# Hand-over from routing to the expert loop: split first weight refill, later overflow slot table, new waits on the SP and Pool queues

A Trainium2 kernel in raw Bass, reviewed for correctness before it was run.

## The reference

~~~python
import math
import jax, jax.numpy as jnp
from jax import lax
import numpy as np
D_MODEL = 1024
BATCH = 1
SEQ = 512
DEPTH = 1
D_ATTN = 512
HEAD_DIM = 64
N_ATTN_HEADS = D_ATTN // HEAD_DIM
D_CONV = D_MODEL - D_ATTN
N_CONV_GROUPS = D_CONV // 64
CONV_WIDTH = 3
Q_BLOCK = 128
D_IN_PROJ = 3 * D_ATTN + 3 * D_CONV
N_GROUPS = 4
EXPERTS_PER_GROUP = 8
N_EXPERTS = N_GROUPS * EXPERTS_PER_GROUP
TOP_K_IN_GROUP = 2
D_EXPERT = 256
DEEPNORM_ALPHA = (2.0 * DEPTH) ** 0.25
DEEPNORM_BETA = (8.0 * DEPTH) ** -0.25
N_ADA = 6
LN_EPS = 1e-5
kernel_name = "hybrid_stickbreak_shortconv_hmoe_deepnorm_adaln"
def _layer_norm(x, g, b):
    xf = x.astype(jnp.float32)
    mu = jnp.mean(xf, axis=-1, keepdims=True)
    var = jnp.mean(jnp.square(xf - mu), axis=-1, keepdims=True)
    y = (xf - mu) * lax.rsqrt(var + LN_EPS)
    return (y * g.astype(jnp.float32) + b.astype(jnp.float32)).astype(x.dtype)
def _stick_breaking_attention(q, k, v):
    seq = q.shape[2]
    scale = HEAD_DIM ** -0.5
    outs = []
    for blk in range(seq // Q_BLOCK):
        start = blk * Q_BLOCK
        end = start + Q_BLOCK
        qb = q[:, :, start:end].astype(jnp.float32)
        kb = k[:, :, :end].astype(jnp.float32)
        vb = v[:, :, :end]
        z = jnp.einsum('bhqd,bhkd->bhqk', qb, kb) * scale
        t_pos = start + jnp.arange(Q_BLOCK)
        s_pos = jnp.arange(end)
        causal = s_pos[None, :] < t_pos[:, None]
        log_stay = jnp.where(causal, jax.nn.log_sigmoid(-z), 0.0)
        log_stay_after = lax.cumsum(log_stay, axis=3, reverse=True) - log_stay
        a = jnp.where(causal, jnp.exp(jax.nn.log_sigmoid(z) + log_stay_after), 0.0)
        outs.append(jnp.einsum('bhqk,bhkd->bhqd', a.astype(vb.dtype), vb))
    return jnp.concatenate(outs, axis=2)
def _causal_depthwise_conv(u, w):
    seq = u.shape[1]
    up = jnp.pad(u, ((0, 0), (CONV_WIDTH - 1, 0), (0, 0)))
    return sum(w[kk][None, None, :] * up[:, kk:kk + seq] for kk in range(CONV_WIDTH))
def _hierarchical_moe(h, w_rg, b_rg, w_re, b_re, w_gate, w_up, w_down):
    t = h.shape[0]
    hf = h.astype(jnp.float32)
    group_logits = hf @ w_rg.astype(jnp.float32) + b_rg.astype(jnp.float32)
    group_probs = jax.nn.softmax(group_logits, axis=-1)
    g_prob, g_idx = lax.top_k(group_probs, 1)
    exp_logits = (hf @ w_re.astype(jnp.float32) + b_re.astype(jnp.float32))
    exp_logits = exp_logits.reshape(t, N_GROUPS, EXPERTS_PER_GROUP)
    sel_logits = jnp.take_along_axis(exp_logits, g_idx[:, :, None], axis=1)[:, 0]
    sel_probs = jax.nn.softmax(sel_logits, axis=-1)
    top_p, top_i = lax.top_k(sel_probs, TOP_K_IN_GROUP)
    top_w = top_p / jnp.sum(top_p, axis=-1, keepdims=True) * g_prob
    in_group = jnp.sum(jax.nn.one_hot(top_i, EXPERTS_PER_GROUP, dtype=jnp.float32)
                       * top_w[:, :, None], axis=1)
    combine = jax.nn.one_hot(g_idx[:, 0], N_GROUPS, dtype=jnp.float32)[:, :, None] \
        * in_group[:, None, :]
    combine = combine.astype(h.dtype)
    w_gate = w_gate.reshape(N_GROUPS, EXPERTS_PER_GROUP, D_MODEL, D_EXPERT)
    w_up = w_up.reshape(N_GROUPS, EXPERTS_PER_GROUP, D_MODEL, D_EXPERT)
    w_down = w_down.reshape(N_GROUPS, EXPERTS_PER_GROUP, D_EXPERT, D_MODEL)
    y = jnp.zeros_like(h)
    for g in range(N_GROUPS):
        hid = jax.nn.silu(jnp.einsum('td,edf->tef', h, w_gate[g])) \
            * jnp.einsum('td,edf->tef', h, w_up[g])
        y = y + jnp.einsum('tef,te,efd->td', hid, combine[:, g], w_down[g])
    return y
def setup_inputs(seed: int = 0) -> dict:
    key = jax.random.key(seed)
    ks = jax.random.split(key, 20)
    f32 = jnp.float32
    d = D_MODEL
    x = jax.random.normal(ks[0], (BATCH, SEQ, d), f32)
    c = jax.random.normal(ks[1], (BATCH, d), f32)
    w_ada = jax.random.normal(ks[2], (DEPTH, d, N_ADA * d), f32) * (0.1 * d ** -0.5)
    ada_noise = 0.01 * jax.random.normal(ks[3], (DEPTH, N_ADA, d), f32)
    gate_bias = jnp.array([0.0, 0.0, 1.0, 0.0, 0.0, 1.0], f32)[None, :, None]
    b_ada = (ada_noise + gate_bias).reshape(DEPTH, N_ADA * d)
    w_in = jax.random.normal(ks[4], (DEPTH, d, D_IN_PROJ), f32) * d ** -0.5
    conv_w = jax.random.normal(ks[5], (DEPTH, CONV_WIDTH, D_CONV), f32) * CONV_WIDTH ** -0.5
    w_out = jax.random.normal(ks[6], (DEPTH, d, d), f32) * (d ** -0.5 * DEEPNORM_BETA)
    ln1_g = 1.0 + 0.01 * jax.random.normal(ks[7], (DEPTH, d), f32)
    ln1_b = 0.01 * jax.random.normal(ks[8], (DEPTH, d), f32)
    w_router_group = jax.random.normal(ks[9], (DEPTH, d, N_GROUPS), f32) * d ** -0.5
    b_router_group = 0.01 * jax.random.normal(ks[10], (DEPTH, N_GROUPS), f32)
    w_router_expert = jax.random.normal(ks[11], (DEPTH, d, N_EXPERTS), f32) * d ** -0.5
    b_router_expert = 0.01 * jax.random.normal(ks[12], (DEPTH, N_EXPERTS), f32)
    w_gate = jax.random.normal(ks[13], (DEPTH, N_EXPERTS, d, D_EXPERT), f32) * d ** -0.5
    w_up = jax.random.normal(ks[14], (DEPTH, N_EXPERTS, d, D_EXPERT), f32) * d ** -0.5
    w_down = jax.random.normal(ks[15], (DEPTH, N_EXPERTS, D_EXPERT, d), f32) \
        * (D_EXPERT ** -0.5 * DEEPNORM_BETA)
    ln2_g = 1.0 + 0.01 * jax.random.normal(ks[16], (DEPTH, d), f32)
    ln2_b = 0.01 * jax.random.normal(ks[17], (DEPTH, d), f32)
    return {"x": x, "c": c, "w_ada": w_ada, "b_ada": b_ada, "w_in": w_in,
            "conv_w": conv_w, "w_out": w_out, "ln1_g": ln1_g, "ln1_b": ln1_b,
            "w_router_group": w_router_group, "b_router_group": b_router_group,
            "w_router_expert": w_router_expert, "b_router_expert": b_router_expert,
            "w_gate": w_gate, "w_up": w_up, "w_down": w_down,
            "ln2_g": ln2_g, "ln2_b": ln2_b}
def reference(x, c, w_ada, b_ada, w_in, conv_w, w_out, ln1_g, ln1_b,
              w_router_group, b_router_group, w_router_expert, b_router_expert,
              w_gate, w_up, w_down, ln2_g, ln2_b):
    bsz, seq, d = x.shape
    for l in range(DEPTH):
        ada = (jax.nn.silu(c) @ w_ada[l] + b_ada[l]).reshape(bsz, N_ADA, d)
        shift1, scale1, gate1, shift2, scale2, gate2 = [ada[:, i][:, None, :] for i in range(N_ADA)]
        h = x * (1.0 + scale1) + shift1
        proj = h @ w_in[l]
        q, k, v, cb, cc, cx = jnp.split(
            proj, np.cumsum([D_ATTN, D_ATTN, D_ATTN, D_CONV, D_CONV]).tolist(), axis=-1)
        to_heads = lambda t: t.reshape(bsz, seq, N_ATTN_HEADS, HEAD_DIM).transpose(0, 2, 1, 3)
        attn = _stick_breaking_attention(to_heads(q), to_heads(k), to_heads(v))
        attn = attn.transpose(0, 2, 1, 3).reshape(bsz, seq, D_ATTN)
        conv = cb * _causal_depthwise_conv(cc * cx, conv_w[l])
        mix = jnp.concatenate([attn, conv], axis=-1) @ w_out[l]
        x = _layer_norm(DEEPNORM_ALPHA * x + gate1 * mix, ln1_g[l], ln1_b[l])
        h2 = (x * (1.0 + scale2) + shift2).reshape(bsz * seq, d)
        moe = _hierarchical_moe(h2, w_router_group[l], b_router_group[l],
                                w_router_expert[l], b_router_expert[l],
                                w_gate[l], w_up[l], w_down[l]).reshape(bsz, seq, d)
        x = _layer_norm(DEEPNORM_ALPHA * x + gate2 * moe, ln2_g[l], ln2_b[l])
    return x
_drawn_inputs = setup_inputs
def setup_inputs(seed=0):
    import zlib
    import numpy as np
    out = dict(_drawn_inputs(seed))
    spreads = {}
    factors = {'ln1_g': 4.21,
     'ln1_b': 4.394,
     'b_router_group': 8.0,
     'b_router_expert': 7.73,
     'ln2_g': 5.714,
     'ln2_b': 5.744}
    for name, (base, spread) in spreads.items():
        noise = np.random.default_rng([zlib.crc32(name.encode()), seed]).standard_normal(out[name].shape)
        drawn = base * np.exp(spread * noise) if base else spread * noise
        out[name] = __import__('jax').numpy.asarray(drawn.astype(out[name].dtype))
    for name, factor in factors.items():
        out[name] = (out[name] * factor).astype(out[name].dtype)
    return out
~~~

## The kernel before

This version passed the check below.

Parts that the change does not touch are left out, as marked.

~~~python
from contextlib import ExitStack
import concourse.bass as bass
from concourse import mybir
F32 = mybir.dt.float32
BF16 = mybir.dt.bfloat16
I32 = mybir.dt.int32
U32 = mybir.dt.uint32
ALU = mybir.AluOpType
ACT = mybir.ActivationFunctionType
AX = mybir.AxisListType.X
P = 128
D = 1024
T = 512
KC = D // P
TC = T // P
DA = 512
HD = 64
NH = DA // HD
NF = DA // P
CONV_W = 3
NG, EPG = 4, 8
NE = NG * EPG
FE = 256
NADA = 6
EPS = 1e-5
ALPHA = 2.0 ** 0.25
BIG = 1e30
GPAD = 8
NR = GPAD + NE
SLOTS = 64
HALF = NE // 2
NPAIR = NE // 2
NOVB = 16
NOVP = NOVB // 2
NCOL = NPAIR + NOVP
RING = 3
LAST0 = (NPAIR + RING - 1) // RING
SKIP = 4096
CW = 256
W_BUFS, ADA_BUFS = 2, 3
NADACH = NADA * D // CW
ADA1 = 2 * D // CW
COLS = [(0, 2), (2, 2), (4, 2), (6, 2)]
GRP = 6
Q, K_, V_, CB, CC, CX = (n * DA // CW for n in range(6))
W_ORDER = [K_ + 1, V_, V_ + 1, CC, CX, CB, CC + 1, CX + 1, CB + 1]
TURNS = "WW" + 9 * "A" + "W" + 3 * "A" + "W" + 3 * "A" + 2 * "W" + "A" + 3 * "W"
# ... lines 48 to 50 left out
SEQ = stage_order()
assert len(SEQ) == len(W_ORDER) + NADACH - ADA1
CONV_OUT = [(kind, f) for g in range(2) for kind in ("cc", "cx", "cb") for f in (2 * g, 2 * g + 1)]
NOWHERE = 1024
OVT = 256
QROW = {3: 0, 2: 512, 0: 896, 1: 1024}
KROW = {0: 0, 1: 512, 3: 896, 2: 1024}
ZW = 1280
NPH = NH // 2
def layer_kernel(nc, x, c, w_ada, b_ada, w_in, conv_w, w_out, ln1_g, ln1_b, w_router_group,
# ... lines 61 to 63 left out
    with ctx:
# ... lines 65 to 67 left out
        def sem(name):
            return ctx.enter_context(nc.semaphore(name))
        KB = 1024
        EXP_B = 24 * KB
# ... lines 72 to 148 left out
        def rtm(name, shape, dt=F32):
# ... lines 150 to 152 left out
            o = rt[0]
            rt[0] += n * (2 if dt == BF16 else 4)
            assert rt[0] <= REST + 28 * KB
            return at(name, shape, o, dt)
# ... lines 157 to 160 left out
        not_g = rtm("not_g", [P, TC, NG])
        t32 = rtm("t32", [P, TC, NE])
        oh = rtm("oh", [P, 2, TC, NE])
        rowhot = rtm("rowhot", [P, 8, P], BF16)
        oh_t = at("oh_t", [P, 2, TC, NE], rt[0] - 2 * 8 * P)
        colhot = rtm("colhot", [P, 8, 3, NPAIR], BF16)
        colhot_ov = rtm("colhot_ov", [P, 8, 3, NOVP], BF16)
        mb = rtm("mb", [P, TC, NE], BF16)
        cum = [rtm(f"cum{n}", [P, 16 + NE]) for n in range(2)]
        g4 = rtm("g4", [P, 2, TC, NG])
        sc = rtm("sc", [P, 20, 2, TC])
        ps = ctx.enter_context(nc.psum_tensor("ps", [P, 8, 512], F32))
        flat = ps.rearrange("p b n -> p (b n)")
        h2_dram = nc.dram_tensor("h2_dram", [T, D], F32, kind="Internal").ap()
        y_dram = nc.dram_tensor("y_dram", [2 * T, D], F32, kind="Internal").ap()
        ld_c, ld_b24, ld_cw, ld_br1, ld_g1, ld_b1, ld_wr, ld_br, ld_wo, ld_g2 = (
            sem(n) for n in ("ld_c", "ld_b24", "ld_cw", "ld_br1", "ld_g1", "ld_b1", "ld_wr", "ld_br", "ld_wo", "ld_g2"))
        ld_w = [sem(f"ld_w{n}") for n in range(W_BUFS)]
        ld_ada_rest = [sem(f"ld_ada_rest{n}") for n in range(ADA_BUFS)]
        ld_ada = [[sem(f"ld_ada{c}{h}") for h in range(2)] for c in range(len(COLS))]
        ld_x, ld_first = ([sem(f"{n}{c}") for c in range(len(COLS))] for n in ("ld_x", "ld_first"))
        ld_gu = [[sem(f"ld_gu{u}{e}") for e in range(2)] for u in range(RING)]
        ld_dn = [[sem(f"ld_dn{u}{e}") for e in range(2)] for u in range(RING)]
        ld_y = [[sem(f"ld_y{i}{k}") for k in range(2)] for i in range(TC)]
        st_h2 = [sem(f"st_h2{n}") for n in range(2)]
        gathered = [sem(f"gathered{u}") for u in range(RING)]
        ov_gathered, xg_clear = sem("ov_gathered"), sem("xg_clear")
        scattered = [sem(f"scattered{u}") for u in range(RING)]
        ov_ld = sem("ov_ld")
        st_out = sem("st_out")
        fills, consts = sem("fills"), sem("consts")
        exp_c, cs_ready = sem("exp_c"), sem("cs_ready")
        ada_done, cols_done = sem("ada_done"), sem("cols_done")
        cw_done, cw_ev = sem("cw_done"), sem("cw_ev")
        xt_done, xt_ev, ht_done = sem("xt_done"), sem("xt_ev"), sem("ht_done")
        proj_done, proj_ev = sem("proj_done"), sem("proj_ev")
        conv_done, conv_ev = sem("conv_done"), sem("conv_ev")
        z_done, stay_done, take_done = sem("z_done"), sem("stay_done"), sem("take_done")
        stay_masked, take_masked, scan_done = sem("stay_masked"), sem("take_masked"), sem("scan_done")
        prob_done, probt_done, probt_ev = sem("prob_done"), sem("probt_done"), sem("probt_ev")
        av_done, av_ev = sem("av_done"), sem("av_ev")
        row_done, row_ev, rows_ready, scaled = sem("row_done"), sem("row_ev"), sem("rows_ready"), sem("scaled")
        out_done, mixg_done, var_done, rstd_done = sem("out_done"), sem("mixg_done"), sem("var_done"), sem("rstd_done")
        h2_done, h2t_done, h2t_ev, logit_done = sem("h2_done"), sem("h2t_done"), sem("h2t_ev"), sem("logit_done")
        gsub_done, gexp_done, esub_done, eexp_done = sem("gsub_done"), sem("gexp_done"), sem("esub_done"), sem("eexp_done")
        mb_done, pos_done, hot_done, tab_done, slots_ready = (
            sem("mb_done"), sem("pos_done"), sem("hot_done"), sem("tab_done"), sem("slots_ready"))
        flag_ready = sem("flag_ready")
        pads = sem("pads")
        shift_done, normed = sem("shift_done"), sem("normed")
        x1_done, pool_did, dve_did = sem("x1_done"), sem("pool_did"), sem("dve_did")
        xe_done, xe_ev, gu_done, silu_done, hid_done = (
            sem("xe_done"), sem("xe_ev"), sem("gu_done"), sem("silu_done"), sem("hid_done"))
        tr_done, tr_ev, dn_done, y_ev = sem("tr_done"), sem("tr_ev"), sem("dn_done"), sem("y_ev")
        xe_half, xe_half_ev = sem("xe_half"), sem("xe_half_ev")
        diag_done, summed = sem("diag_done"), sem("summed")
        centred, divided, fin_done = sem("centred"), sem("divided"), [sem(f"fin_done{i}") for i in range(TC)]
        def wait(eng, s, n):
            if not isinstance(n, int) or n > 0:
                eng.wait_ge(s, n)
        def w_cols(i):
            return slice(i * CW, (i + 1) * CW)
        def acc_of(i):
            return acc_rows[:, w_cols(i - ADA1)]
        def conv_before(kind, f):
            return CONV_OUT.index((kind, f)) + 1
        ROW_BANK = (0, 1, 2, 3, 0, 1, 6, 7)
        PROJ_USED = [8, 12, 16]
# ... lines 229 to 255 left out
        def _(sp):
# ... lines 257 to 260 left out
            def load_cols(c):
                k, m = COLS[c]
                rows = w_ada[0].rearrange("(p k) n -> p k n", k=KC)
                for half in range(2):
                    ks = slice(half * KC // 2, (half + 1) * KC // 2)
                    for s in range(2):
                        sp.dma_start(ada_in[c][:, ks, s], rows[:, ks, s * D + k * P:s * D + (k + m) * P]
                                     ).then_inc(ld_ada[c][half], 16)
            def load_first(c):
                k, m = COLS[c]
# ... lines 271 to 284 left out
            for what in SEQ:
                kind, i = what
                buf, ld, before_it = stage_of(what)
                if before_it > 0:
                    released(sp, ("w", W_ORDER[w_at[what] - W_BUFS]) if kind == "w" else ("ada", i - ADA_BUFS))
                elif kind == "w":
                    sp.wait_ge(ada_done, 1)
                elif i - ADA1 < 2:
                    sp.wait_ge(ada_done, 2)
                src = w_ada[0].rearrange("(p k) n -> p k n", k=KC) if kind == "ada" else \
                    w_in[0].rearrange("(k p) n -> p k n", p=P)
                sp.dma_start(buf[:], src[:, :, w_cols(i)]).then_inc(ld, 16)
            sp.wait_ge(ada_done, len(COLS) + NADACH - ADA1 - 1)
            sp.dma_start(w_r[:, :, 0:NG], w_router_group[0].rearrange("(p k) g -> p k g", k=KC)).then_inc(ld_wr, 16)
# ... lines 299 to 301 left out
            sp.dma_start(wo[:], w_out[0].rearrange("(k p) n -> p k n", p=P)).then_inc(ld_wo, 16)
            def load_gu(u, e, ex):
                for g, w in enumerate((w_gate, w_up)):
                    src = w[0, bass.ds(ex, 1)].rearrange("o (p k) f -> p (o k) f", k=KC)
                    sp.dma_start(w_gu[u][e][:, g], src).then_inc(ld_gu[u][e], 16)
            def load_dn(u, e, ex):
                src = w_down[0, bass.ds(ex, 1)].rearrange("o (a p) n -> p (o a) n", p=P)
                sp.dma_start(w_dn[u][e][:], src).then_inc(ld_dn[u][e], 16)
            sp.wait_ge(row_done, 6)
            sp.wait_ge(ada_done, len(COLS) + NADACH - ADA1)
            for j in range(RING):
                if j == 1:
                    sp.wait_ge(av_done, NH // 2)
                    sp.wait_ge(conv_ev, len(CONV_OUT))
                if j == 2:
                    sp.wait_ge(out_done, 2 * TC)
                for e in range(2):
                    if (j, e) == (2, 1):
                        sp.wait_ge(logit_done, TC)
                    load_gu(j, e, j + e * HALF)
                    if (j, e) == (2, 1):
                        for n in range(2):
                            sp.wait_ge(st_h2[n], 32)
                    if (j, e) != (0, 1):
                        load_dn(j, e, j + e * HALF)
            sp.wait_ge(row_done, 8)
            load_dn(0, 1, HALF)
            def refill(i, u, first=False):
                j3 = RING * i - RING + u
                sp.wait_ge(gu_done, 2 * j3 + 1)
                load_gu(u, 0, RING * i + u)
                if not first:
                    sp.wait_ge(dn_done, 2 * j3)
                    load_dn((u - 1) % RING, 1, RING * i + u - 1 + HALF)
                sp.wait_ge(gu_done, 2 * j3 + 2)
                load_gu(u, 1, RING * i + u + HALF)
                sp.wait_ge(dn_done, 2 * j3 + 1)
                load_dn(u, 0, RING * i + u)
            for u in range(RING):
                refill(1, u, first=u == 0)
            with sp.Fori(2, NPAIR // RING) as i:
                for u in range(RING):
                    refill(i, u)
            refill(NPAIR // RING, 0)
            sp.wait_ge(dn_done, NE - 2 * RING)
            load_dn(0, 1, NPAIR - 1 + HALF)
            sp.wait_ge(flag_ready, 1)
            more = sp.value_load(flag[0:1, 0:1], min_val=0, max_val=NOVB)
            with sp.If(more > 0):
                with sp.Fori(0, NOVP) as j:
                    sp.wait_ge(dn_done, NE + 2 * j)
                    for e in range(2):
                        ex = sp.value_load(blk_exp[0:1, bass.ds(j + e * NOVP, 1)], min_val=0, max_val=NE - 1)
                        for g, w in enumerate((w_gate, w_up)):
                            sp.dma_start(w_gu[0][e][:, g], w[0, bass.ds(ex, 1)].rearrange("o (p k) f -> p (o k) f", k=KC)
                                         ).then_inc(ov_ld, 16)
                        sp.dma_start(w_dn[0][e][:], w_down[0, bass.ds(ex, 1)].rearrange("o (a p) n -> p (o a) n", p=P)
                                     ).then_inc(ov_ld, 16)
                sp.wait_ge(scattered[0], 16 * (LAST0 + NOVP))
            sp.wait_ge(dn_done, NE - 3)
            sp.dma_start(g2r[:], ln2_g[0].partition_broadcast(P)).then_inc(ld_g2, 16)
# ... lines 363 to 381 left out
        def _(pool):
# ... lines 383 to 392 left out
            g.iota(highv[:], [[0, 2], [2 * P, TC]], base=0, channel_multiplier=0, allow_small_or_imprecise_dtypes=True)
            pool.wait_ge(fills, 5)
            g.affine_select(out=ident[:], in_=ident[:], compare_op=ALU.not_equal, fill=1.0, base=0,
                            pattern=[[-1, P]], channel_multiplier=1).then_inc(consts, 1)
            g.affine_select(out=before[:], in_=ones_b[:], compare_op=ALU.is_gt, fill=0.0, base=0,
                            pattern=[[1, P]], channel_multiplier=-1)
            g.memset(block_end[:], 0.0).then_inc(consts, 1)
            pool.wait_ge(consts, 2)
            for i in range(TC):
                end = QROW[i] + (i + 1) * P
                g.memset(block_end[:, end - 1:end], 1.0).then_inc(consts, 1)
            pool.wait_ge(ada_done, len(COLS))
            for n in range(2):
                g.memset(stay[n][:, ZW:ZW + 1], 1.0).then_inc(consts, 1)
# ... lines 407 to 413 left out
            for h in range(NH):
                pool.wait_ge(stay_done, h + 1)
                mask(stay[h % 2], 1.0, stay_masked)
                pool.wait_ge(take_done, h + 1)
                mask(prob[h % 2], 0.0, take_masked)
            pool.wait_ge(rows_ready, 1)
            g.tensor_scalar(g1r[:], g1r[:], ALPHA, None, ALU.mult).then_inc(scaled, 1)
            g.tensor_scalar(b1r[:], b1r[:], ALPHA, None, ALU.mult).then_inc(scaled, 1)
            def inv_std(n):
                pool.wait_ge(var_done, n + 1)
                g.tensor_tensor(rstd[:, n:n + 1], var_e[:, n:n + 1], mh[:], ALU.pow).then_inc(rstd_done, 1)
            def x1_rows(i):
                pool.wait_ge(scaled, 2)
                pool.wait_ge(normed, i + 1)
                g.tensor_tensor(xs[:, i], xs[:, i], g1r[:], ALU.mult).then_inc(pool_did, 1)
                pool.wait_ge(pool_did, i + 1)
                g.tensor_tensor(xs[:, i], xs[:, i], b1r[:], ALU.add).then_inc(x1_done, 1)
            def gather(j, buf, sem_done):
                g.indirect_dma_start(out=buf[:], out_offset=None, in_=h2_dram,
                                     in_offset=bass.IndirectOffsetOnAxis(ap=slot_tok[:, j:j + 1], axis=0),
                                     bounds_check=T - 1, oob_is_err=False).then_inc(sem_done, 16)
            def scatter(j, buf, sem_done):
                g.indirect_dma_start(out=y_dram, out_offset=bass.IndirectOffsetOnAxis(ap=slot_row[:, j:j + 1], axis=0),
                                     in_=buf[:], in_offset=None,
                                     bounds_check=2 * T - 1, oob_is_err=False).then_inc(sem_done, 16)
            def inv_std_shift(n):
                inv_std(n)
                pool.wait_ge(rstd_done, n + 1)
                g.tensor_tensor(shift_n[:, n:n + 1], neg_mean[:, n:n + 1], rstd[:, n:n + 1], ALU.mult).then_inc(shift_done, 1)
            for i in range(TC):
                inv_std_shift(i)
                if i < TC - 1:
                    x1_rows(i)
            pool.wait_ge(out_done, 2 * TC)
            g.memset(xg[0][:], 0.0).then_inc(xg_clear, 1)
            pool.wait_ge(mixg_done, 2 * TC)
            g.memset(xg[1][:], 0.0).then_inc(xg_clear, 1)
            pool.wait_ge(slots_ready, 1)
            for n in range(2):
                pool.wait_ge(st_h2[n], 32)
            for j in range(RING):
                if j == 2:
                    x1_rows(TC - 1)
                    pool.wait_ge(x1_done, TC)
                    g.memset(xg[2][:], 0.0).then_inc(xg_clear, 1)
                pool.wait_ge(xg_clear, j + 1)
                gather(j, xg[j], gathered[j])
            for j in range(NPAIR):
                u = j % RING
                if j + RING < NPAIR:
                    pool.wait_ge(xe_done, j + 1)
                    gather(j + RING, xg[u], gathered[u])
                pool.wait_ge(y_ev, 2 * j + 2)
                scatter(j, ysb[u], scattered[u])
            pool.wait_ge(flag_ready, 1)
            more = pool.value_load(flag[0:1, 0:1], min_val=0, max_val=NOVB)
            with pool.If(more > 0):
                pool.wait_ge(xe_done, NPAIR)
                for j in range(NOVP):
                    pool.wait_ge(xe_done, NPAIR + j)
                    gather(NPAIR + j, xg[0], ov_gathered)
                    pool.wait_ge(y_ev, NE + 2 * j + 2)
                    scatter(NPAIR + j, ysb[0], scattered[0])
            inv_std(TC)
            inv_std_shift(TC + 1)
            pool.wait_ge(divided, 1)
            g.tensor_tensor(xs[:, 1], xs[:, 1], g2r[:], ALU.mult).then_inc(pool_did, 1)
            inv_std(TC + 2)
            inv_std(TC + 3)
            pool.wait_ge(pool_did, TC + 1)
            g.tensor_tensor(xs[:, 1], xs[:, 1], bb2r[:], ALU.add).then_inc(fin_done[1], 1)
        @block.scalar
        def _(act):
# ... lines 487 to 498 left out
            for n in range(16):
                act.wait_ge(proj_done, n + 1)
                src = ps[:, n % 8]
                if n < 4:
                    s.mul(qT[:, n], src, HD ** -0.5).then_inc(proj_ev, 1)
                elif n < 8:
                    s.copy(kT[:, n - 4], src).then_inc(proj_ev, 1)
                else:
                    half, i = divmod(n - 8, TC)
                    s.copy(v[:, i, w_cols(half)], src[:, 0:CW]).then_inc(proj_ev, 1)
            def sigmoids(h):
                act.wait_ge(z_done, h // 2 + 1)
# ... lines 511 to 545 left out
            def row_out(r):
                act.wait_ge(row_done, r + 1)
                dst = (gate1r, b2r, a2r, gate2r)[r // 2]
                s.copy(dst[:, (r % 2) * 512:(r % 2 + 1) * 512], ps[:, ROW_BANK[r]]).then_inc(row_ev, 1)
            act.wait_ge(conv_done, len(CONV_OUT))
            for r in range(6):
# ... lines 552 to 568 left out
            for half in range(2):
                ks = slice(half * KC // 2, (half + 1) * KC // 2)
                act.wait_ge(h2t_done, TC + half)
                act.wait_ge(logit_done, TC - 1)
                s.copy(h2T[:, ks].rearrange("p k t -> p (k t)"), flat[:, half * 512:(half + 1) * 512]).then_inc(h2t_ev, 1)
            normal(TC - 1)
            act.wait_ge(gsub_done, 1)
# ... lines 576 to 580 left out
            def xe_copy(j, u):
                act.wait_ge(xe_done, j + 1)
                if not isinstance(j, int) or j >= RING:
                    act.wait_ge(gu_done, 2 * j - 2 * RING + 2)
                s.copy(xT[u].rearrange("p k t -> p (k t)"), flat[:, 0:D]).then_inc(xe_ev, 1)
            def hid_t(y, e):
                act.wait_ge(tr_done, y + 1)
# ... lines 588 to 590 left out
            def silu(y, e):
                act.wait_ge(gu_done, y + 1)
                if not isinstance(y, int) or y >= 2:
                    act.wait_ge(hid_done, y - 1)
# ... lines 595 to 606 left out
            act.wait_ge(xe_done, 1)
            s.copy(xT[0][:, KC // 2:].rearrange("p k t -> p (k t)"), flat[:, 512:D]).then_inc(xe_ev, 1)
            for u in range(RING):
                pair(0, u, first=u == 0)
# ... lines 611 to 614 left out
            hid_t(NE - 1, 1)
            act.wait_ge(flag_ready, 1)
            more = act.value_load(flag[0:1, 0:1], min_val=0, max_val=NOVB)
            with act.If(more > 0):
                with act.Fori(0, NOVP) as j:
                    act.wait_ge(xe_done, NPAIR + j + 1)
                    s.copy(xT[0].rearrange("p k t -> p (k t)"), flat[:, 0:D]).then_inc(xe_ev, 1)
                    for e in range(2):
                        act.wait_ge(gu_done, NE + 2 * j + e + 1)
                        s.activation(silu_sb[e][:], ps[:, 2 + e, 0:P], ACT.Silu).then_inc(silu_done, 1)
                        act.wait_ge(tr_done, NE + 2 * j + e + 1)
# ... lines 626 to 632 left out
        def _(dve):
# ... lines 634 to 680 left out
            w.tensor_copy(b_cols[:, 0], shift_b).then_inc(cw_ev, 1)
            w.tensor_scalar(b_cols[:, 1], scale_b, 1.0, None, ALU.add).then_inc(cw_ev, 1)
            dve.wait_ge(cw_ev, 3)
            for c in range(len(COLS)):
# ... lines 685 to 718 left out
            for p in range(NPH):
# ... lines 720 to 724 left out
                for i in ada_in_pair[p]:
                    ada(i)
            dve.wait_ge(row_ev, 6)
            dve.wait_ge(ld_g1, 16)
            dve.wait_ge(ld_b1, 16)
# ... lines 730 to 735 left out
            def moments(n):
                settle()
                link(w.bn_aggr(mv[:, n], bn[:]))
                if n < TC + 2:
                    did(w.tensor_scalar(neg_mean[:, n:n + 1], mv[:, n, 0:1], -1.0, None, ALU.mult))
                w.tensor_scalar(var_e[:, n:n + 1], mv[:, n, 1:2], EPS, None, ALU.add).then_inc(var_done, 1)
            for i in range(TC):
                wait(dve, h2_done, i)
# ... lines 744 to 804 left out
            MO = T // SLOTS - 1
# ... lines 806 to 833 left out
            link(w.scalar_tensor_tensor(out=rowv, in0=beyond, scalar=float(NOWHERE), in1=rowv, op0=ALU.mult, op1=ALU.add))
            row_hot(rowv).then_inc(hot_done, 1)
            w.tensor_tensor(g4[:, 0], lg[:, :, 0:NG], g_top[:, :, 0:1].to_broadcast([P, TC, NG]), ALU.subtract
                            ).then_inc(gsub_done, 1)
# ... lines 838 to 868 left out
            link(w.scalar_tensor_tensor(out=colo, in0=blk0, scalar=-1.0, in1=over, op0=ALU.add, op1=ALU.add))
            link(w.tensor_scalar(q2, colo, float(NOVP), None, ALU.is_ge))
            link(w.scalar_tensor_tensor(out=colo, in0=q2, scalar=-float(NOVP), in1=colo, op0=ALU.mult, op1=ALU.add))
            link(w.tensor_tensor(tmp, q2, over, ALU.subtract))
            link(w.scalar_tensor_tensor(out=rowv, in0=tmp, scalar=float(SLOTS), in1=pos, op0=ALU.mult, op1=ALU.add))
            link(w.tensor_scalar(tmp, beyond, -1.0, -float(NOWHERE), ALU.add, ALU.mult))
            link(w.tensor_tensor(rowv, rowv, tmp, ALU.add))
            for half in range(2):
                b3 = oh_t[:].rearrange("p k c e -> p (k c) e")
                link(w.tensor_tensor(b3, incl.unsqueeze(1).to_broadcast([P, 8, NE]),
                                     iota[:, 8 * half:8 * half + 8].unsqueeze(2).to_broadcast([P, 8, NE]), ALU.is_le))
                link(w.tensor_reduce(sc[:, 15 + half].rearrange("p k c -> p (k c)"), b3, AX, ALU.add))
            link(w.tensor_scalar(blk_exp[:], sc[:, 15:17].rearrange("p n k c -> p (n k c)"), float(NE - 1), None, ALU.min))
            column_hot(colhot_ov, colo, NOVP)
            settle()
            row_hot(rowv).then_inc(hot_done, 1)
            def overflow_slots():
                dve.wait_ge(tab_done, 2)
                link(slots_of(ps[:, 5, OVT:OVT + 3 * NOVP].rearrange("p (s n) -> p s n", s=3), NPAIR, NOVP))
                w.tensor_copy(flag[:], incl[:, NE - 1:NE]).then_inc(flag_ready, 1)
                dve.wait_ge(flag_ready, 1)
            def hidden(y, e):
                dve.wait_ge(silu_done, y + 1)
                if not isinstance(y, int) or y >= 2:
                    dve.wait_ge(tr_done, y - 1)
                w.tensor_tensor(hid[e][:], ps[:, 2 + e, P:2 * P], silu_sb[e][:], ALU.mult).then_inc(hid_done, 1)
            def y_out(y, e, u, i=0):
                dve.wait_ge(dn_done, y + 1)
                if e == 0 and (not isinstance(i, int) or i > 0):
                    dve.wait_ge(scattered[u], 16 * i)
                for b in range(2):
                    ins = w.tensor_tensor(ysb[u][e * HD:(e + 1) * HD, b * 512:(b + 1) * 512],
                                          ps[b * HD:(b + 1) * HD, 6 + e, :],
                                          gate2r[b * HD:(b + 1) * HD, b * 512:(b + 1) * 512], ALU.mult)
                ins.then_inc(y_ev, 1)
            def pair(i, u, first=False):
                j = RING * i + u
                hidden(2 * j, 0)
                if first:
                    overflow_slots()
                else:
                    y_out(2 * j - 1, 1, (u - 1) % RING)
                hidden(2 * j + 1, 1)
                y_out(2 * j, 0, u, i)
            dve.wait_ge(row_ev, 8)
            for u in range(RING):
                pair(0, u, first=u == 0)
            with dve.Fori(1, NPAIR // RING) as i:
                for u in range(RING):
                    pair(i, u)
            dve.wait_ge(xe_done, NPAIR - 2)
            for i in range(1, TC):
                for k in range(2):
                    w.tensor_scalar(diag[:, i - 1, k], ident[:], wk[:, k, i:i + 1], None, ALU.mult).then_inc(diag_done, 1)
            pair(NPAIR // RING, 0)
            y_out(NE - 1, 1, 0)
            more = dve.value_load(flag[0:1, 0:1], min_val=0, max_val=NOVB)
            with dve.If(more > 0):
                with dve.Fori(0, NOVP) as j:
                    dve.wait_ge(scattered[0], 16 * LAST0 + 16 * j)
                    for e in range(2):
                        dve.wait_ge(silu_done, NE + 2 * j + e + 1)
                        w.tensor_tensor(hid[e][:], ps[:, 2 + e, P:2 * P], silu_sb[e][:], ALU.mult).then_inc(hid_done, 1)
                        dve.wait_ge(dn_done, NE + 2 * j + e + 1)
# ... lines 933 to 936 left out
                        ins.then_inc(y_ev, 1)
            def statistics(i, src):
                for n in range(2):
                    did(w.bn_stats(bn[:, n], src[:, n * 512:(n + 1) * 512]))
                moments(TC + i)
            def centre(i, src):
                settle()
                w.scalar_tensor_tensor(out=xs[:, i], in0=src, scalar=mv[:, TC + i, 0:1], in1=g2r[:],
                                       op0=ALU.subtract, op1=ALU.mult).then_inc(centred, 1)
            def finish(i, cols):
# ... lines 947 to 973 left out
        def _(pe):
# ... lines 975 to 1110 left out
            def transpose_h2(i, halves=1):
                pe.wait_ge(row_ev, 6)
                if i > 0:
                    pe.wait_ge(h2t_ev, i)
                for half in range(halves):
                    pe.wait_ge(h2_done, i + 1 + half)
                    for k in range(half * KC // halves, (half + 1) * KC // halves):
                        ins = t.transpose(flat[:, k * P:(k + 1) * P], by_channel(h2p[i % 2])[:, k], ident[:])
                    ins.then_inc(h2t_done, 1)
            def route(i, halves=1):
                for half in range(halves):
                    pe.wait_ge(h2t_ev, i + 1 + half)
                    for k in range(half * KC // halves, (half + 1) * KC // halves):
                        ins = t.matmul(ps[:, 2 + i // 3, i % 3 * NR:(i % 3 + 1) * NR], h2T[:, k], w_r[:, k],
# ... lines 1125 to 1132 left out
            for r in (4, 5):
                pe.wait_ge(row_ev, r - 3)
                spread_row(r)
            project_out(1)
# ... lines 1137 to 1149 left out
            t.matmul(ps[:, 5, 0:P], before[:], m2d, start=True, stop=False, skip_group_check=True)
            for c in range(1, TC):
                t.matmul(ps[:, 5, c * NE:P], ones_b[:], m2d[:, 0:(TC - c) * NE], start=False, stop=False, skip_group_check=True)
            for c in range(TC):
                ins = t.matmul(ps[:, 5, P:P + NE], ones_b[:], mb[:, c], start=False, stop=c == TC - 1, skip_group_check=True)
            ins.then_inc(pos_done, 1)
            def slot_table(n, to, cols):
                pe.wait_ge(hot_done, n)
                for c in range(8):
                    ins = t.matmul(to, rowhot[:, c], cols[:, c].rearrange("p s n -> p (s n)"), start=c == 0, stop=c == 7)
                ins.then_inc(tab_done, 1)
            slot_table(1, ps[:, 4, 0:3 * NPAIR], colhot)
            pe.wait_ge(ada_done, len(COLS) + NADACH - ADA1)
            for r in (6, 7):
                spread_row(r)
            def expert_rows(u, sem_done, sem_half=None):
                for k in range(KC):
                    if sem_half is not None and k == KC // 2:
                        ins.then_inc(sem_half, 1)
                    ins = t.transpose(flat[:, k * P:(k + 1) * P], by_channel(xg[u])[:, k], ident[:])
                ins.then_inc(sem_done, 1)
            def gate_up(e, u, slot, sem_done, second_half=None):
                for k in range(KC):
                    if second_half is not None and k == KC // 2:
                        pe.wait_ge(second_half, 1)
                    for a in range(2):
                        ins = t.matmul(ps[a * SLOTS:(a + 1) * SLOTS, 2 + e, 0:2 * P],
                                       xT[u][:, k, e * SLOTS:(e + 1) * SLOTS],
                                       w_gu[slot][e][:, :, k, a * P:(a + 1) * P], start=k == 0, stop=k == KC - 1)
                ins.then_inc(sem_done, 1)
            def down(e, slot, sem_done):
                for a in range(2):
                    for b in range(2):
                        ins = t.matmul(ps[b * SLOTS:(b + 1) * SLOTS, 6 + e, :], hidT[e][:, a * SLOTS:(a + 1) * SLOTS],
                                       w_dn[slot][e][:, a, b * 512:(b + 1) * 512], start=a == 0, stop=a == 1)
                ins.then_inc(sem_done, 1)
            def turn(y, e):
                pe.wait_ge(hid_done, y + 1)
                if not isinstance(y, int) or y >= 2:
                    pe.wait_ge(tr_ev, y - 1)
                t.transpose(ps[:, 4 + e, 0:P], hid[e][:], ident[:]).then_inc(tr_done, 1)
            def finish(y, e, u, i):
                pe.wait_ge(tr_ev, y + 1)
                pe.wait_ge(ld_dn[u][e], 16 * (i + 1))
                if not isinstance(y, int) or y >= 2:
                    pe.wait_ge(y_ev, y - 1)
                down(e, u, dn_done)
            def pair(i, u, first=False, last=False):
                j = RING * i + u
                pu, pi = ((u - 1) % RING, i - 1 if u == 0 else i)
                if not first:
                    turn(2 * j - 1, 1)
                if first:
                    pe.wait_ge(xe_half_ev, 1)
                else:
                    pe.wait_ge(xe_ev, j + 1)
                pe.wait_ge(ld_gu[u][0], 32 * (i + 1))
                if not first:
                    pe.wait_ge(hid_done, 2 * j - 1)
                gate_up(0, u, u, gu_done, xe_ev if first else None)
                if first:
                    slot_table(2, ps[:, 5, OVT:OVT + 3 * NOVP], colhot_ov)
                    pe.wait_ge(row_ev, 8)
                else:
                    finish(2 * j - 1, 1, pu, pi)
                turn(2 * j, 0)
                pe.wait_ge(ld_gu[u][1], 32 * (i + 1))
                if not first:
                    pe.wait_ge(hid_done, 2 * j)
                gate_up(1, u, u, gu_done)
                if not last:
                    nu = (u + 1) % RING
                    pe.wait_ge(gathered[nu], 16 * ((i + 1 if nu == 0 else i) + 1))
                    pe.wait_ge(xe_ev, j + 1)
                    expert_rows(nu, xe_done)
                finish(2 * j, 0, u, i)
            pe.wait_ge(gathered[0], 16)
            expert_rows(0, xe_done, xe_half)
            for u in range(RING):
                pair(0, u, first=u == 0)
            with pe.Fori(1, NPAIR // RING) as i:
                for u in range(RING):
                    pair(i, u)
            pair(NPAIR // RING, 0, last=True)
            turn(NE - 1, 1)
            finish(NE - 1, 1, 0, NPAIR // RING)
            pe.wait_ge(flag_ready, 1)
            more = pe.value_load(flag[0:1, 0:1], min_val=0, max_val=NOVB)
            with pe.If(more > 0):
                with pe.Fori(0, NOVP) as j:
                    pe.wait_ge(ov_gathered, 16 * (j + 1))
                    pe.wait_ge(y_ev, NE + 2 * j)
                    expert_rows(0, xe_done)
                    pe.wait_ge(xe_ev, NPAIR + j + 1)
                    pe.wait_ge(ov_ld, 96 * (j + 1))
                    for e in range(2):
                        gate_up(e, 0, 0, gu_done)
                        pe.wait_ge(hid_done, NE + 2 * j + e + 1)
                        t.transpose(ps[:, 4 + e, 0:P], hid[e][:], ident[:]).then_inc(tr_done, 1)
                        pe.wait_ge(tr_ev, NE + 2 * j + e + 1)
                        down(e, 0, dn_done)
            pe.wait_ge(x1_done, TC)
# ... lines 1252 to 1263 left out
_INS = ["x", "c", "w_ada", "b_ada", "w_in", "conv_w", "w_out", "ln1_g", "ln1_b", "w_router_group",
        "b_router_group", "w_router_expert", "b_router_expert", "w_gate", "w_up", "w_down", "ln2_g", "ln2_b"]
_OUTS = [((1, T, D), "float32")]
def kernel(**inputs):
# ... lines 1268 to 1273 left out
    for name in _INS:
        a = _np.ascontiguousarray(inputs[name])
        arrays[f"in_{name}_dram"] = a
        args.append(nc.dram_tensor(f"in_{name}_dram", a.shape, _mybir.dt.from_np(a.dtype), kind="ExternalInput").ap())
    for i, (shape, dtype) in enumerate(_OUTS):
        dt = _mybir.dt.from_np(_np.dtype(dtype))
        args.append(nc.dram_tensor(f"out_{i}_dram", shape, dt, kind="ExternalOutput").ap())
# ... lines 1281 to 1284 left out
~~~

## The change

The change shortens the start of the expert phase. The first refill of weight slot 0 is cut in two, so that half of expert 3's gate and up weights can stream in as soon as the first four contraction steps of the first gate/up product are done. The overflow slot table and the Vector work on it move behind the second gate/up product and the next row transposes, off the path of the first pair. The first late `w_down` load now waits for the first gather, and Pool's last residual rows wait until the routing arithmetic is finished, so that neither competes with the critical work.

~~~diff
--- before.py
+++ after.py
@@ -178,8 +178,9 @@
         ld_w = [sem(f"ld_w{n}") for n in range(W_BUFS)]
         ld_ada_rest = [sem(f"ld_ada_rest{n}") for n in range(ADA_BUFS)]
         ld_ada = [[sem(f"ld_ada{c}{h}") for h in range(2)] for c in range(len(COLS))]
         ld_x, ld_first = ([sem(f"{n}{c}") for c in range(len(COLS))] for n in ("ld_x", "ld_first"))
+        half_done, ld_half = sem("half_done"), sem("ld_half")
         ld_gu = [[sem(f"ld_gu{u}{e}") for e in range(2)] for u in range(RING)]
         ld_dn = [[sem(f"ld_dn{u}{e}") for e in range(2)] for u in range(RING)]
         ld_y = [[sem(f"ld_y{i}{k}") for k in range(2)] for i in range(TC)]
         st_h2 = [sem(f"st_h2{n}") for n in range(2)]
@@ -324,13 +325,22 @@
                             sp.wait_ge(st_h2[n], 32)
                     if (j, e) != (0, 1):
                         load_dn(j, e, j + e * HALF)
             sp.wait_ge(row_done, 8)
+            sp.wait_ge(gathered[0], 16)
             load_dn(0, 1, HALF)
             def refill(i, u, first=False):
                 j3 = RING * i - RING + u
-                sp.wait_ge(gu_done, 2 * j3 + 1)
-                load_gu(u, 0, RING * i + u)
+                if first:
+                    for half, (used, landed_sem) in enumerate(((half_done, ld_half), (gu_done, ld_gu[u][0]))):
+                        ks = slice(half * KC // 2, (half + 1) * KC // 2)
+                        sp.wait_ge(used, 1)
+                        for g, w in enumerate((w_gate, w_up)):
+                            src = w[0, RING].rearrange("(p k) f -> p k f", k=KC)
+                            sp.dma_start(w_gu[u][0][:, g, ks], src[:, ks]).then_inc(landed_sem, 16)
+                else:
+                    sp.wait_ge(gu_done, 2 * j3 + 1)
+                    load_gu(u, 0, RING * i + u)
                 if not first:
                     sp.wait_ge(dn_done, 2 * j3)
                     load_dn((u - 1) % RING, 1, RING * i + u - 1 + HALF)
                 sp.wait_ge(gu_done, 2 * j3 + 2)
@@ -452,8 +462,9 @@
             for n in range(2):
                 pool.wait_ge(st_h2[n], 32)
             for j in range(RING):
                 if j == 2:
+                    pool.wait_ge(hot_done, 2)
                     x1_rows(TC - 1)
                     pool.wait_ge(x1_done, TC)
                     g.memset(xg[2][:], 0.0).then_inc(xg_clear, 1)
                 pool.wait_ge(xg_clear, j + 1)
@@ -903,13 +914,13 @@
                 ins.then_inc(y_ev, 1)
             def pair(i, u, first=False):
                 j = RING * i + u
                 hidden(2 * j, 0)
+                if not first:
+                    y_out(2 * j - 1, 1, (u - 1) % RING)
+                hidden(2 * j + 1, 1)
                 if first:
                     overflow_slots()
-                else:
-                    y_out(2 * j - 1, 1, (u - 1) % RING)
-                hidden(2 * j + 1, 1)
                 y_out(2 * j, 0, u, i)
             dve.wait_ge(row_ev, 8)
             for u in range(RING):
                 pair(0, u, first=u == 0)
@@ -1167,11 +1178,12 @@
                     if sem_half is not None and k == KC // 2:
                         ins.then_inc(sem_half, 1)
                     ins = t.transpose(flat[:, k * P:(k + 1) * P], by_channel(xg[u])[:, k], ident[:])
                 ins.then_inc(sem_done, 1)
-            def gate_up(e, u, slot, sem_done, second_half=None):
+            def gate_up(e, u, slot, sem_done, second_half=None, sem_half=None):
                 for k in range(KC):
                     if second_half is not None and k == KC // 2:
+                        ins.then_inc(sem_half, 1)
                         pe.wait_ge(second_half, 1)
                     for a in range(2):
                         ins = t.matmul(ps[a * SLOTS:(a + 1) * SLOTS, 2 + e, 0:2 * P],
                                        xT[u][:, k, e * SLOTS:(e + 1) * SLOTS],
@@ -1205,13 +1217,10 @@
                     pe.wait_ge(xe_ev, j + 1)
                 pe.wait_ge(ld_gu[u][0], 32 * (i + 1))
                 if not first:
                     pe.wait_ge(hid_done, 2 * j - 1)
-                gate_up(0, u, u, gu_done, xe_ev if first else None)
-                if first:
-                    slot_table(2, ps[:, 5, OVT:OVT + 3 * NOVP], colhot_ov)
-                    pe.wait_ge(row_ev, 8)
-                else:
+                gate_up(0, u, u, gu_done, *((xe_ev, half_done) if first else ()))
+                if not first:
                     finish(2 * j - 1, 1, pu, pi)
                 turn(2 * j, 0)
                 pe.wait_ge(ld_gu[u][1], 32 * (i + 1))
                 if not first:
@@ -1221,13 +1230,19 @@
                     nu = (u + 1) % RING
                     pe.wait_ge(gathered[nu], 16 * ((i + 1 if nu == 0 else i) + 1))
                     pe.wait_ge(xe_ev, j + 1)
                     expert_rows(nu, xe_done)
+                if first:
+                    slot_table(2, ps[:, 5, OVT:OVT + 3 * NOVP], colhot_ov)
+                    pe.wait_ge(row_ev, 8)
                 finish(2 * j, 0, u, i)
+                if first:
+                    pe.wait_ge(flag_ready, 1)
             pe.wait_ge(gathered[0], 16)
             expert_rows(0, xe_done, xe_half)
             for u in range(RING):
                 pair(0, u, first=u == 0)
+            pe.wait_ge(ld_half, 32)
             with pe.Fori(1, NPAIR // RING) as i:
                 for u in range(RING):
                     pair(i, u)
             pair(NPAIR // RING, 0, last=True)
~~~

## The check

The check is the build for the chip, then a run in the instruction-level simulator with its race detector on. The run must end, and the outputs must be finite and agree with the reference within bounds. The ways it can end:

A. it passes
B. a data race: two accesses to the same memory (SBUF, PSUM or DRAM) that nothing orders, a PSUM bank conflict among them
C. a semaphore race: a wait that different increments can meet, or an increment or clear that is not ordered with a wait and can change what the wait sees
D. deadlock or hang: instructions wait on each other for ever, whether the build finds the cycle, the simulator stops, or the run times out
E. NaN or inf turns up in an output or on the way
F. wrong values: finite, but they differ from the reference by more than the check allows
G. a read of memory that was never written or still holds another tile's data, or an access out of bounds
H. the build refuses the kernel: no space, an operand or instruction that the hardware rules do not allow, or a check of the builder such as low-precision accumulation
I. the chip stops the program with an error

## The review, before the run

**Split refill of `w_gu[0][0]`.** `refill(1, 0, first=True)` has j3 = 0 and fetches expert RING = 3, the same expert as before.
- Half 0 writes k 0..3 after `half_done >= 1`. That increment sits on the k = 3, a = 1 matmul, the last reader of those slices, and matmuls complete in order.
- Half 1 writes k 4..7 after `gu_done >= 1`. The remaining matmuls read only k 4..7, so half 0 overlaps them on disjoint bytes. The matmul operand `[:, :, k, ...]` is strided over gate and up. A detector that used bounding ranges would object, but the unchanged `ada_in[c][:, ks, s]` loads already interleave in the same way.
- Counts: `ld_half` receives 2 x 16 = 32, and `ld_gu[0][0]` goes from 32 to 64.
- `pair(1, 0)` waits for 32 * 2 = 64 on `ld_gu[0][0]`, and `pe.wait_ge(ld_half, 32)` stands before the `Fori`. Both halves have therefore landed before they are read.
- The next refill waits for `gu_done >= 7`, which follows those reads.
- The first `ld_gu[0][0] >= 32` wait cannot be met by the refill, because the refill follows the matmuls behind that wait.

**Bank 5.** `slot_table(2, ...)` writes columns 256..279, the Vector engine reads them in `overflow_slots`, and `turn(1, 1)` later writes columns 0..127 of the same bank. Formerly `hid_done >= 2` implied that the read was over. Now `hidden(1, 1)` precedes the read, so that implication is gone. The new `pe.wait_ge(flag_ready, 1)` at the end of the first pair replaces it, since `flag` is copied after `link(slots_of(...))`. Earlier readers of bank 5 are covered by `hot_done >= 2`.

**Banks 6 and 7.** `row_ev >= 8` moved later but still stands before `finish(0, 0)`, the first `down`. Banks 2, 3 and 4 keep their `hid_done` and `tr_ev` guards.

**Deadlock.**
- PE order is gate_up 0, turn 0, gate_up 1, rows of pair 1, table 2, down 0, flag wait.
- Vector order is hidden 0, hidden 1, overflow, y_out 0.
- `hidden(1, 1)` needs `silu_done` 2, hence `gu_done` 2, which comes before the table. Overflow needs `tab_done` 2. `y_out(0)` needs `dn_done` 1, issued before PE waits for the flag. No cycle.
- `expert_rows(1)` needs `gathered[1]`, which Pool issues before its new `hot_done >= 2` wait. The second `hot_done` is raised before the Vector pairs begin, and no visible Vector wait before it needs Pool's last rows.
- SP's `gathered[0] >= 16` depends on routing and the h2 stores. The first pair's weights `ld_gu[0][*]` and `ld_dn[0][0]` were issued earlier. The second gather on that semaphore follows `xe_done` 1, so 16 means the first gather alone.

**Shapes.** `w[0, RING]` gives [1024, 256]. The rearranged half is [128, 4, 256], matching `w_gu[0][0][:, g, ks]`. In `gate_up`, `ins` exists when k reaches 4, and both optional arguments are passed together. Two more semaphores on roughly 140 stay under the 256 on the core, of which some are reserved.

**Least trust: SBUF overlays.** `rowhot` and `colhot_ov` are now read after `hid[1]`, `silu_sb[1]`, `hidT[0]`, `xT[1]`, `w_gu[0][1]` and `xg[1]` may be written, and the allocation lines are not shown. In the old order, `incl` (very likely in the same routing area) was read by `overflow_slots` with nothing ordering that read before writes to `silu_sb[1]`, `hidT[0]`, `xT[1]`, `xg[1]` or `w_gu[0][1]`. That version passed, so an overlay with them is unlikely. `hid[1]` lacks this evidence, but its twin `hid[0]` was already written while the table was live. `ysb[0]` is still written only after `dn_done` 1, behind the table.

**Numerics.** The same products in the same accumulation order; no change.

A 86%, B 7%, C 1%, D 3%, E 0.5%, F 1%, G 0.5%, H 0.5%, I 0.5%

Forecast: A

## The result

The version passed the check. It also gave the right result on a Trainium2 chip.

## An earlier try

An earlier version of this change failed with a data race:

~~~text
PsumBankConflict: PSUM bank conflict (core 0): DVE READ(ps) and the earlier PE WRITE(ps) both use PSUM bank 5, partitions 0-31, and nothing orders them: the earlier instruction is PE instruction #632 and engine DVE is only synchronized with PE instructions through #627. Two engines may not access one 2048-byte PSUM bank within the same 32-partition quadrant at the same time, reads included and whether or not their bytes overlap (here partitions 0-127 on PE and 0-127 on DVE): the bank is one single-ported RAM per partition and the hardware does not arbitrate. On trn2 the NEFF runs to completion and NRT reports TRAINIUM_NC_ERROR_TYPE_PSUM_COLLISION (NRT_EXEC_COMPLETED_WITH_ERR, code 1004), a colliding read can return corrupted data and a colliding Activation or DVE write is mostly dropped; measured for every pairing of a PE write, an Activation read or write and a DVE read or write in one block, clean across quadrants and across banks. Order the two with a semaphore wait, or put them on different banks. (neuron-cc's scheduler fences such pairs, in a pass concourse does not run; Tile serializes the accesses to each PSUM bank.)
[cut]
~~~

From that version to this one:

~~~diff
--- before.py
+++ after.py
@@ -1229,18 +1229,20 @@
                 if not last:
                     nu = (u + 1) % RING
                     pe.wait_ge(gathered[nu], 16 * ((i + 1 if nu == 0 else i) + 1))
                     pe.wait_ge(xe_ev, j + 1)
                     expert_rows(nu, xe_done)
                 if first:
                     slot_table(2, ps[:, 5, OVT:OVT + 3 * NOVP], colhot_ov)
                     pe.wait_ge(row_ev, 8)
                 finish(2 * j, 0, u, i)
+                if first:
+                    pe.wait_ge(flag_ready, 1)
             pe.wait_ge(gathered[0], 16)
             expert_rows(0, xe_done, xe_half)
             for u in range(RING):
                 pair(0, u, first=u == 0)
             pe.wait_ge(ld_half, 32)
             with pe.Fori(1, NPAIR // RING) as i:
                 for u in range(RING):
                     pair(i, u)
             pair(NPAIR // RING, 0, last=True)
~~~

## Which parts matter

Each of these was run through the same check:

- the change without its part at lines 328 to 332 (from `load_dn(0, 1, HALF)`) of the kernel before: deadlocked ("DeadlockException: Deadlock detected! / simulate(): machine quiescent with 5 timeline(s) still parked — deadlock: /   core 0 I-1131: parked on SemWait { wait: SyncWait { sync_type: semaphore, id: 224, ant_name: Some("tr_done"), wait_mode: sem_ge_reg, wait_value: None, wait_reg: Some("Activation_tmp_1127") }, receive_overhead_ns: 4 }")
- the change without its part at lines 1225 to 1230 (from `finish(2 * j, 0, u, i)`) of the kernel before: deadlocked ("DeadlockException: Deadlock detected! / simulate(): machine quiescent with 10 timeline(s) still parked — deadlock: /   core 0 I-1102: parked on SemWait { wait: SyncWait { sync_type: semaphore, id: 224, ant_name: Some("tr_done"), wait_mode: sem_ge_imm, wait_value: Some(3), wait_reg: None }, receive_overhead_ns: 4 }")

## Why

The version passed the check, so it ended, reported no race and agreed with the reference. Four places carry the risk.

**Bank 5.** PE's second table writes columns 256 to 279 of bank 5. `overflow_slots` reads them on the Vector engine after `dve.wait_ge(tab_done, 2)`. PE's next write to that bank is the transpose of `turn(1, 1)`, which opens `pair(0, 1)` and writes columns 0 to 127.

Before the change, the read stood ahead of `hidden(2 * j + 1, 1)`, so the `hid_done >= 2` wait in `turn(1, 1)` also meant that the read was over. Now `hidden(1, 1)` comes first, and `hid_done` says nothing about the read. The replacement is `pe.wait_ge(flag_ready, 1)` after the first `finish(2 * j, 0, u, i)`; `flag` is copied after the `link(slots_of(...))` that reads the bank.

The earlier try differs by this wait alone and failed with a bank 5 conflict between a Vector read and a PE write. The message puts the write at #632 and the last ordered PE instruction at #627. If waits carry no numbers, #627 is the table's last matmul, #628 to #631 are the four matmuls of `down`, and #632 is the transpose of `turn(1, 1)`. The columns do not overlap, but the message counts the bank within a quadrant.

The new wait closes no cycle. PE posts `tab_done` 2 before it waits for `flag_ready`, and the Vector engine needs nothing later from PE to raise it.

**The moved table.** `slot_table(2, ...)` was removed from its old place and re-added after `expert_rows(nu, xe_done)`. In the run without the part that re-adds it, which by its line numbers also holds the `flag_ready` and `ld_half` waits, nothing raises `tab_done` to 2.
- On the Vector engine, `overflow_slots()` follows `hidden(1, 1)` and precedes `hidden(2, 0)`, so it stops at `tab_done` with `hid_done` at 2.
- PE goes on to `turn(2, 0)`, which needs `hid_done >= 3` and would raise `tr_done` to 3.
- The tool shows an instruction parked on `tr_done` at 3, as this predicts.

**The split refill.** The DMAs into k 0..3 wait for `half_done`, which sits on the k = 3, a = 1 matmul. Those into k 4..7 wait for `gu_done >= 1`. The arrivals are counted apart: `ld_half` gets 2 x 16 = 32, and `ld_gu[0][0]` goes from 32 to 64, as `pair(1, 0)` expects. Posting both halves to `ld_gu[0][0]` would let its 64 be met by half 0 before half 1 landed (not run).

In the run without SP's part, no DMA raises `ld_half`. PE has `pe.wait_ge(ld_half, 32)` after its three `pair(0, u)` calls and before its `Fori`. Those calls raise `tr_done` five times, and the next increment, `turn(5, 1)`, stands behind the wait. The tool shows an Activation wait on `tr_done` with a register value, which fits a wait in that engine's loop. That part appears to cover SP's `gathered[0]` wait as well, but a missing wait there could not leave `ld_half` at zero.

**New waits on SP and Pool.** `gathered[0] >= 16` can only be met by the first gather, since the next on that semaphore follows `xe_done` 1. The Vector engine raises `hot_done` 2 before its pairs begin.

**Not settled.** Leaving out only `pe.wait_ge(ld_half, 32)`, the `hot_done` wait or the `gathered[0]` wait was not run; the last two may matter only for speed. The allocation lines that would show which expert-phase buffers share bytes with `rowhot` and `colhot_ov` are left out; the clean run speaks for them. Nothing shows whether these inputs took the overflow branch.

## On a chip

This version also gave the right result on a Trainium2 chip. A correct chip run would not prove the order on bank 5, because a collision needs the two accesses to overlap in time and the Trainium skill's page "PSUM — Partial Sum Buffer" says the hardware neither arbitrates nor stalls; the proof is the `flag_ready` wait in the code. Other inputs, which may send a different number of rows to the overflow branch, stay open, and nothing shown covers them.

## The review in hindsight

The forecast of A was right. The deciding step was the bank 5 paragraph: it asked what the old order had implied, found that "`hid_done >= 2` implied that the read was over" no longer held, and named `pe.wait_ge(flag_ready, 1)` as the replacement. The earlier try without that line failed at exactly this bank. The review also treated the disjoint columns as no protection, which the tool message confirms.

Its counts for the split refill (32 on `ld_half`, 64 on `ld_gu[0][0]`, `gu_done >= 7` for the next refill) agree with the code, and the deadlock in the run without SP's part fits the wait on `ld_half`; it does not test the other two.

It gave least trust to SBUF overlays, whose addresses lie in lines left out, and argued from the passing predecessor that a clash was unlikely. That was an inference marked as such, and the clean run bears it out. Bank 5 was a place where the change was in fact one wait from failing.

## What to carry to other kernels

When an instruction moves past a semaphore increment on its engine, list what the waiters on that semaphore used to learn from it. If one of them relied on the moved instruction being finished, give it a new wait, and judge PSUM by bank and quadrant rather than by columns, as the earlier try shows. When a load is split or a producer moved, check that each wait, new or old, still has its increments on the other engine: both runs with one side left out deadlocked, and the stuck wait the tool printed was on `tr_done`, a semaphore downstream of the missing one.
